# A change to a kernel

A Trainium2 kernel in Tile. Each change is traced through the code before it is run; then its result is given, and at the end why.

## The inputs

From the reference program:

~~~python
D_MODEL = 2048
BATCH = 1
SEQ = 256
DEPTH = 2
DEC_BATCH = 1
DEC_SEQ = 32
PAST_LEN = 256
CHUNK = 64
Q_BLOCK = 128
N_MIXERS = 2
N_RG = (DEPTH + 1) // 2
N_ATTN = DEPTH // 2
D_RNN = D_MODEL
RG_BLOCKS = 16
RG_BLK = D_RNN // RG_BLOCKS
RG_CONV_W = 4
RG_C = 8.0
N_HEADS = 8
HEAD_DIM = D_MODEL // (2 * N_HEADS)
D_ATT = 2 * N_HEADS * HEAD_DIM
D_FF = 5632
FFN_CONV_W = 3
EPS = 1e-6
NEG_INF = -1e30
kernel_name = "hybrid_rglru_diffattn_convffn_stream_step"
_drawn_inputs = setup_inputs
def setup_inputs(seed: int = 0) -> dict:
    key = jax.random.key(seed)
    ks = jax.random.split(key, 32)
    f32 = jnp.float32
    nrm = lambda k, shape, s: jax.random.normal(k, shape, f32) * s
    u_lam = jax.random.uniform(ks[13], (N_RG, D_RNN), f32, minval=0.9, maxval=0.999)
    return {
        "x_prompt": nrm(ks[0], (BATCH, SEQ, D_MODEL), 1.0),
        "x_sample": nrm(ks[1], (DEC_BATCH, DEC_SEQ, D_MODEL), 1.0),
        "state_rglru_conv": nrm(ks[2], (N_RG, DEC_BATCH, RG_CONV_W - 1, D_RNN), 1.0),
        "state_rglru_h": nrm(ks[3], (N_RG, DEC_BATCH, D_RNN), 0.5),
        "cache_attn_k": nrm(ks[4], (N_ATTN, DEC_BATCH, PAST_LEN, 2 * N_HEADS, HEAD_DIM), 1.0),
        "cache_attn_v": nrm(ks[5], (N_ATTN, DEC_BATCH, PAST_LEN, N_HEADS, 2 * HEAD_DIM), 1.0),
        "state_ffn_conv": nrm(ks[6], (DEPTH, DEC_BATCH, FFN_CONV_W - 1, 2 * D_FF), 1.0),
        "rg_norm": 1.0 + nrm(ks[7], (N_RG, D_MODEL), 0.02),
        "rg_w_in": nrm(ks[8], (N_RG, D_MODEL, 2 * D_RNN), D_MODEL ** -0.5),
        "rg_conv_w": nrm(ks[9], (N_RG, RG_CONV_W, D_RNN), RG_CONV_W ** -0.5),
        "rg_conv_b": nrm(ks[10], (N_RG, D_RNN), 0.01),
        "rg_gate_w": nrm(ks[11], (N_RG, RG_BLOCKS, RG_BLK, 2 * RG_BLK), RG_BLK ** -0.5),
        "rg_gate_b": nrm(ks[12], (N_RG, RG_BLOCKS, 2 * RG_BLK), 0.01),
        "rg_log_lambda": jnp.log(u_lam) - jnp.log1p(-u_lam),
        "rg_w_out": nrm(ks[14], (N_RG, D_RNN, D_MODEL), D_RNN ** -0.5),
        "at_norm": 1.0 + nrm(ks[15], (N_ATTN, D_MODEL), 0.02),
        "at_w_qkv": nrm(ks[16], (N_ATTN, D_MODEL, 3 * D_ATT), D_MODEL ** -0.5),
        "at_lambda": nrm(ks[17], (N_ATTN, 4, HEAD_DIM), 0.1),
        "at_subln": 1.0 + nrm(ks[18], (N_ATTN, 2 * HEAD_DIM), 0.02),
        "at_w_out": nrm(ks[19], (N_ATTN, D_ATT, D_MODEL), D_ATT ** -0.5),
        "ffn_norm": 1.0 + nrm(ks[20], (DEPTH, D_MODEL), 0.02),
        "ffn_w_up": nrm(ks[21], (DEPTH, D_MODEL, 2 * D_FF), D_MODEL ** -0.5),
        "ffn_conv_w": nrm(ks[22], (DEPTH, FFN_CONV_W, 2 * D_FF), FFN_CONV_W ** -0.5),
        "ffn_conv_b": nrm(ks[23], (DEPTH, 2 * D_FF), 0.01),
        "ffn_w_down": nrm(ks[24], (DEPTH, D_FF, D_MODEL), D_FF ** -0.5),
        "final_norm": 1.0 + nrm(ks[25], (D_MODEL,), 0.02),
    }
def setup_inputs(seed=0):
    import zlib
    import numpy as np
    out = dict(_drawn_inputs(seed))
    spreads = {}
    factors = {'rg_gate_b': 8.0,
     'at_norm': 2.732,
     'at_subln': 5.736,
     'ffn_conv_b': 4.666,
     'final_norm': 2.722}
    for name, (base, spread) in spreads.items():
        noise = np.random.default_rng([zlib.crc32(name.encode()), seed]).standard_normal(out[name].shape)
        drawn = base * np.exp(spread * noise) if base else spread * noise
        out[name] = __import__('jax').numpy.asarray(drawn.astype(out[name].dtype))
    for name, factor in factors.items():
        out[name] = (out[name] * factor).astype(out[name].dtype)
    return out
~~~

## The kernel

This version passes the check below.

~~~python
import math
from contextlib import ExitStack
import numpy as np
import concourse.bacc as bacc
import concourse.bass as bass
import concourse.tile as tile
from concourse import bass_utils, mybir
from concourse.masks import make_identity
F32 = mybir.dt.float32
F32R = mybir.dt.float32r
I32 = mybir.dt.int32
AF = mybir.ActivationFunctionType
OP = mybir.AluOpType
AX = mybir.AxisListType
P = 128
D = 2048
NS, NP = 32, 256
T = NS + NP
KC = D // P
DFF = 5632
NF = DFF // P
HALF = NF // 2
NH = 8
EPS = 1e-6
NEG = -1e30
LAM0 = 0.8 - 0.6 * math.exp(-0.3 * 1)
SCALE = 128.0 ** -0.5
REC_W = 296
REC_N = 292
REC_P = 36
UP_W = 292
UP_N = 290
UP_P = 34
RG_COLS = {}
FF_COLS = {}
def _cols(table, parts):
    off = 0
    for name, n in parts:
        table[name] = (off, n)
        off += n
    return off
N_RG = _cols(RG_COLS, [("norm", KC), ("cw", 4 * KC), ("cb", KC), ("gb", 2 * KC), ("ll", KC),
                       ("h0", KC), ("hist", 3 * KC), ("an", KC), ("sub", 2), ("fin", KC)])
N_FF = _cols(FF_COLS, [("n0", KC), ("n1", KC)]
             + [(f"{k}{l}", n * 2 * NF) for l in range(2) for k, n in (("w", 3), ("b", 1), ("h", 2))])
class Stream:
    def __init__(self):
        self.units = []
        self.pending = []
        self.done = set()
        self.seq = 0
    def at(self, due, fn):
        self.pending.append((due, self.seq, fn))
        self.seq += 1
    def chain(self, base, *stages):
        if stages:
            lag, fn = stages[0]
            def run():
                fn()
                self.chain(base, *stages[1:])
            self.at(base + lag, run)
    def run_due(self, now):
        while True:
            ready = [e for e in self.pending if e[0] <= now]
            if not ready:
                return
            e = min(ready, key=lambda a: (a[0], a[1]))
            self.pending.remove(e)
            e[2]()
    def force(self, keys):
        while any(k not in self.done for k in keys):
            e = min(self.pending, key=lambda a: (a[0], a[1]))
            self.pending.remove(e)
            e[2]()
def trunk(ctx, tc, d, prefetch=5, ahead=3):
    nc = tc.nc
    S = Stream()
    const = ctx.enter_context(tc.tile_pool(name="const", bufs=1))
    main = ctx.enter_context(tc.tile_pool(name="main", bufs=1))
    wpool = ctx.enter_context(tc.tile_pool(name="wpool", bufs=4))
    com = ctx.enter_context(tc.tile_pool(name="com", bufs=2))
    pacc = ctx.enter_context(tc.tile_pool(name="pacc", bufs=4, space=bass.MemoryType.PSUM))
    psS = ctx.enter_context(tc.tile_pool(name="psS", bufs=1, space=bass.MemoryType.PSUM))
    psA = ctx.enter_context(tc.tile_pool(name="psA", bufs=2, space=bass.MemoryType.PSUM))
    x = [main.tile([P, T], F32, tag=f"x{c}", name=f"x{c}") for c in range(KC)]
    xh = [main.tile([P, T], F32R, tag=f"xh{c}", name=f"xh{c}") for c in range(KC)]
    xl = [main.tile([P, T], F32R, tag=f"xl{c}", name=f"xl{c}") for c in range(KC)]
    Hh = [main.tile([P, T], F32R, tag=f"Hh{c}", name=f"Hh{c}") for c in range(KC)]
    Hl = [main.tile([P, T], F32R, tag=f"Hl{c}", name=f"Hl{c}") for c in range(KC)]
    crg = const.tile([P, N_RG], F32, tag="crg", name="crg")
    cff = const.tile([P, N_FF], F32, tag="cff", name="cff")
    ones = const.tile([P, P], F32, tag="ones", name="ones")
    ident = const.tile([P, P], F32, tag="ident", name="ident")
    lam = const.tile([P, 4], F32, tag="lam", name="lam")
    spc = const.tile([P, 6, KC], F32, tag="spc", name="spc")
    subc = const.tile([P, 2], F32, tag="subc", name="subc")
    st_conv = const.tile([P, KC, 2, 3], F32, tag="st_conv", name="st_conv")
    st_h = const.tile([P, KC, 2], F32, tag="st_h", name="st_h")
    st_ff = const.tile([P, 2 * NF, 2, 2], F32, tag="st_ff", name="st_ff")
    def rg(name, i, n=1):
        o = RG_COLS[name][0] + i
        return crg[:, o:o + n]
    def ff(name, i, n=1):
        o = FF_COLS[name][0] + i
        return cff[:, o:o + n]
    def r32(t):
        return t.bitcast(F32)
    def split(hi, lo, src):
        nc.scalar.activation(hi, src, AF.Copy)
        nc.vector.tensor_sub(lo, src, r32(hi))
    def norm_hi(c, gcol):
        nc.scalar.activation(xh[c], x[c], AF.Copy, scale=gcol)
    def norm_lo(c, gcol, key):
        nc.vector.scalar_tensor_tensor(xl[c], x[c], gcol, r32(xh[c]), op0=OP.mult, op1=OP.subtract)
        S.done.add((key, c))
    acc_box = {}
    def norm_sq(c, odd=False):
        sq = com.tile([P, T], F32, tag="sq", name="sq", bufs=4)
        nc.scalar.activation(sq, x[c], AF.Square)
        if c == 0:
            acc_box["a"] = com.tile([P, T], F32, tag="ssq", name="ssq", bufs=1)
            nc.gpsimd.tensor_copy(acc_box["a"], sq)
        elif odd:
            if c == 1:
                acc_box["b"] = rgp.tile([P, T], F32, tag="t", name="ssq1", bufs=4)
                nc.vector.tensor_copy(acc_box["b"], sq)
            else:
                nc.vector.tensor_add(acc_box["b"], acc_box["b"], sq)
        elif c == KC - 1:
            acc_box["b"] = sq
        else:
            nc.gpsimd.tensor_add(acc_box["a"], acc_box["a"], sq)
    def rsqrt_steps(total, n, tag, bufs):
        v = com.tile([P, T], F32, tag="nv", name="nv", bufs=1)
        z = com.tile([P, T], F32, tag="nz", name="nz", bufs=1)
        y = com.tile([P, T], F32, tag=tag, name=tag, bufs=bufs)
        def guess():
            nc.vector.tensor_scalar(v, total, 1.0 / n, EPS, op0=OP.mult, op1=OP.add)
            nc.vector.tensor_scalar(y.bitcast(I32), v.bitcast(I32), -0.5, float(0x5F3759DF),
                                    op0=OP.mult, op1=OP.add)
        def cubic():
            nc.vector.tensor_mul(z, y, y)
            nc.vector.tensor_mul(z, z, v)
            nc.vector.scalar_tensor_tensor(z, z, -10.0 / 3.0, z, op0=OP.add, op1=OP.mult)
            nc.vector.scalar_tensor_tensor(y, z, 5.0, y, op0=OP.add, op1=OP.mult)
        def newton():
            nc.vector.tensor_mul(z, y, y)
            nc.vector.scalar_tensor_tensor(z, z, -0.5 * (3.0 / 8.0) ** 3, v, op0=OP.mult, op1=OP.mult)
            nc.vector.scalar_tensor_tensor(y, z, 1.5 * 3.0 / 8.0, y, op0=OP.add, op1=OP.mult)
        return y, guess, cubic, newton
    def rsqrt_row(total, n, tag, bufs):
        y, *steps = rsqrt_steps(total, n, tag, bufs)
        for f in steps:
            f()
        return y
    rb_box = {}
    def norm_row(key):
        ps = psA.tile([P, 512], F32, tag="A", name="ssq_ps")
        nc.tensor.matmul(ps[:, :T], ones, acc_box["a"], start=True, stop=False)
        nc.tensor.matmul(ps[:, :T], ones, acc_box["b"], start=False, stop=True)
        rb_box["r"] = rsqrt_row(ps[:, :T], D, "rb", 1)
        S.done.add((key, "r"))
    def evac_scaled(dst, ps, key):
        S.force([(key, "r")])
        nc.vector.tensor_mul(dst, ps, rb_box["r"][:, :ps.shape[-1]])
    def tile_units(src, m, k0, cuts, hi, lo, need, done, bank=None):
        st = {"ps": None, "bank": bank}
        out = []
        n = sum(cuts)
        a = 0
        for w in cuts:
            ks = list(range(a, a + w))
            out.append(dict(src=src[m, :, (k0 + a) * P:(k0 + a + w) * P], ks=ks, hi=hi, lo=lo, st=st,
                            first=a == 0, last=a + w == n, need=[need(k) for k in ks], done=done,
                            pre=None))
            a += w
        return out
    def phase(tiles, group):
        out = []
        head, rest = tiles[:group], tiles[group:]
        for i in range(max(len(t) for t in head)):
            for t in head:
                if i < len(t):
                    out.append(t[i])
        for t in rest:
            out += t
        S.units += out
        return out
    def residual_done(m, gcol, key, final, late=0):
        def done(i, ps):
            def s1():
                nc.vector.tensor_add(x[m], x[m], ps[:, :T])
                if final is None:
                    return
                if final:
                    norm_sq(m)
                    nc.scalar.activation(x[m], x[m], AF.Copy, scale=gcol)
                    S.done.add((key, m))
                    return
                norm_hi(m, gcol)
                norm_sq(m)
                S.at(i + 2 + late, lambda: norm_lo(m, gcol, key))
            S.at(i + 1, s1)
            if final is not None and m == KC - 1:
                S.at(i + 3, lambda: norm_row(key))
        return done
    rgp_cm = tc.tile_pool(name="rgp", bufs=2)
    rgp = rgp_cm.__enter__()
    pools = {"rg": (rgp_cm, rgp)}
    recbuf = [rgp.tile([P, REC_W], F32, tag=f"rec{i}", name=f"rec{i}", bufs=1) for i in range(2)]
    lamb = rgp.tile([P, 4, P], F32, tag="lamb", name="lamb", bufs=1)
    rgs = {}
    gws = {}
    def gate_weights_load(n):
        raw = rgp.tile([P, 256], F32, tag="gwr", name="gwr")
        nc.sync.dma_start(raw, d["w_gate"][n])
        gws[n] = raw
    def gate_weights_split(n):
        hi = rgp.tile([P, 256], F32R, tag="gwh", name="gwh")
        lo = rgp.tile([P, 256], F32R, tag="gwl", name="gwl")
        split(hi, lo, gws[n])
        gws[n] = (hi, lo)
    def rec_done(n):
        def done(i, ps):
            buf = recbuf[n % 2]
            e = rgs[n] = {}
            k = n % 2
            def s1():
                gate_weights_load(n)
                nc.gpsimd.tensor_copy(buf[:, 0:3], rg("hist", 3 * n, 3))
                S.force([("n0", "r")])
                rb = rb_box["r"]
                nc.vector.tensor_mul(buf[:, 3:35], ps[:, 0:NS], rb[:, 0:NS])
                nc.vector.tensor_mul(buf[:, 39:295], ps[:, NS:T], rb[:, NS:T])
                e["xc"] = rgp.tile([P, REC_N], F32, tag="xc", name="xc", bufs=4)
                nc.scalar.activation(e["xc"], buf[:, 0:REC_N], AF.Identity,
                                     scale=rg("cw", n), bias=rg("cb", n))
                nc.gpsimd.tensor_copy(st_conv[:, n, 0, :], buf[:, 292:295])
                nc.gpsimd.tensor_copy(st_conv[:, n, 1, :], buf[:, 32:35])
            def s2():
                for t in range(1, 4):
                    nc.vector.scalar_tensor_tensor(e["xc"], buf[:, t:t + REC_N], rg("cw", t * KC + n),
                                                   e["xc"], op0=OP.mult, op1=OP.add)
            def s3():
                e["h"] = rgp.tile([P, REC_N], F32R, tag="xch", name="xch")
                nc.scalar.activation(e["h"], e["xc"], AF.Copy)
                gate_weights_split(n)
            def s4():
                e["l"] = rgp.tile([P, REC_N], F32R, tag="xcl", name="xcl")
                nc.vector.tensor_sub(e["l"], e["xc"], r32(e["h"]))
            def s6():
                gp = psS.tile([P, 2, 512], F32, tag="S", name="gate_ps")
                e["gp"] = gp
                wh, wl = gws[n]
                for j in range(2):
                    c0 = j * P
                    o = gp[:, j, :REC_N]
                    nc.tensor.matmul(o, wh[:, c0:c0 + P], e["h"], start=True, stop=False)
                    nc.tensor.matmul(o, wh[:, c0:c0 + P], e["l"], start=False, stop=False)
                    nc.tensor.matmul(o, wl[:, c0:c0 + P], e["h"], start=False, stop=True)
            def s7():
                gp = e["gp"]
                r = rgp.tile([P, REC_N], F32, tag="r", name="r", bufs=2)
                e["i"] = rgp.tile([P, REC_N], F32, tag="ip", name="ip", bufs=4)
                nc.scalar.activation(r, gp[:, 0, :REC_N], AF.Sigmoid, bias=rg("gb", 2 * n))
                nc.scalar.activation(e["i"], gp[:, 1, :REC_N], AF.Sigmoid, bias=rg("gb", 2 * n + 1))
                e["t"] = rgp.tile([P, REC_N], F32, tag="t", name="t", bufs=4)
                nc.scalar.activation(e["t"], r, AF.Tanh, scale=spc[:, 0, n:n + 1])
                e["q"] = rgp.tile([P, REC_N], F32, tag="q", name="q", bufs=2)
                nc.scalar.activation(e["q"], e["t"], AF.Copy, bias=1.0)
                nc.gpsimd.tensor_mul(e["i"], e["i"], e["xc"])
            def s8():
                nc.vector.reciprocal(e["q"], e["q"])
                nc.gpsimd.tensor_mul(e["i"], e["i"], e["q"])
            def s9():
                e["a"] = rgp.tile([P, REC_N], F32, tag="a", name="a", bufs=4)
                nc.scalar.activation(e["a"], e["q"], AF.Copy, scale=2.0, bias=-1.0)
            w = 2 + n if n < 2 else 0
            stages = [(1, s1), (2, s2), (3, s3), (4, s4)]
            stages += [(t + w, f) for t, f in ((6, s6), (7, s7), (8, s8), (9, s9))]
            if k == 1:
                def s10():
                    for q in (n - 1, n):
                        u = rgs[q]
                        nc.scalar.activation(u["t"], u["t"], AF.Sqrt, scale=4.0)
                        nc.gpsimd.tensor_mul(u["i"], u["i"], u["t"])
                def s11(q):
                    def f():
                        u = rgs[q]
                        u["hs"] = rgp.tile([P, T], F32, tag="hs", name="hs", bufs=4)
                        nc.vector.tensor_tensor_scan(u["hs"][:, 0:NS], u["a"][:, 0:NS], u["i"][:, 0:NS],
                                                     rg("h0", q), op0=OP.mult, op1=OP.add)
                        nc.vector.tensor_tensor_scan(u["hs"][:, NS:T], u["a"][:, REC_P:REC_N],
                                                     u["i"][:, REC_P:REC_N], 0.0,
                                                     op0=OP.mult, op1=OP.add)
                        nc.gpsimd.tensor_copy(st_h[:, q, :], u["hs"][:, NS - 1:T:NP])
                        S.done.add(("hs", q))
                    return f
                stages += [(10 + w, s10), (11 + w, s11(n - 1)), (12 + w, s11(n))]
            S.chain(i, *stages)
        return done
    def gate_done(n):
        def done(i, ps):
            e = {}
            k = n % 2
            def s1():
                e["y"] = rgp.tile([P, T], F32, tag="y", name="y", bufs=4)
                evac_scaled(e["y"], ps[:, :T], "n0")
            def s2():
                nc.scalar.activation(e["y"], e["y"], AF.Gelu_apprx_tanh)
            def s3():
                nc.gpsimd.tensor_mul(e["y"], e["y"], rgs[n]["hs"])
            def s4():
                nc.scalar.activation(Hh[n], e["y"], AF.Copy)
            def s5():
                nc.vector.tensor_sub(Hl[n], e["y"], r32(Hh[n]))
                S.done.add(("H0", n))
            w = 0 if k else 2
            S.at(i + 1, s1)
            S.at(i + 2 + w, s2)
            due = [i + 3 + w]
            def poll():
                if ("hs", n) in S.done:
                    s3()
                    S.chain(due[0], (1, s4), (2, s5))
                else:
                    due[0] += 1
                    S.at(due[0], poll)
            S.at(due[0], poll)
        return done
    ffx = {}
    def up_done(l, half, j, branch, pair):
        def done(i, ps):
            f = branch * NF + half * HALF + j
            key = f"n{2 * l + 1}"
            def s1():
                buf = pair.setdefault(("buf", branch), ffx["buf"][ffx["n"] % 3])
                ffx["n"] += 1
                nc.gpsimd.tensor_copy(buf[:, 0:2], ff(f"h{l}", 2 * f, 2))
                S.force([(key, "r")])
                rb = rb_box["r"]
                nc.vector.tensor_mul(buf[:, 2:34], ps[:, 0:NS], rb[:, 0:NS])
                nc.vector.tensor_mul(buf[:, 36:292], ps[:, NS:T], rb[:, NS:T])
                c = pair[branch] = ffx["pool"].tile([P, UP_N], F32, tag=f"c{branch}", name="c")
                nc.scalar.activation(c, buf[:, 0:UP_N], AF.Identity,
                                     scale=ff(f"w{l}", f), bias=ff(f"b{l}", f))
                nc.gpsimd.tensor_copy(st_ff[:, f, 0, :], buf[:, 290:292])
                nc.gpsimd.tensor_copy(st_ff[:, f, 1, :], buf[:, 32:34])
            def s2():
                c, buf = pair[branch], pair[("buf", branch)]
                for t in range(1, 3):
                    nc.vector.scalar_tensor_tensor(c, buf[:, t:t + UP_N], ff(f"w{l}", t * 2 * NF + f), c,
                                                   op0=OP.mult, op1=OP.add)
            def s3():
                nc.scalar.activation(pair[0], pair[0], AF.Gelu_apprx_tanh)
            def s3b():
                h = pair["h"] = ffx["pool"].tile([P, T], F32, tag="h", name="h")
                g, u = pair[0], pair[1]
                nc.vector.tensor_mul(h[:, 0:NS], g[:, 0:NS], u[:, 0:NS])
                nc.vector.tensor_mul(h[:, NS:T], g[:, UP_P:UP_N], u[:, UP_P:UP_N])
                nc.scalar.activation(ffx["h"][j], h, AF.Copy)
            def s4():
                nc.vector.tensor_sub(ffx["l"][j], pair["h"], r32(ffx["h"][j]))
                S.done.add((("up", l, half), j))
            if branch == 0:
                S.chain(i, (1, s1), (2, s2), (3, s3))
            else:
                S.chain(i, (1, s1), (2, s2), (3, s3b), (4, s4))
        return done
    at = {}
    def head_cache_load(h):
        p = at["pool"]
        kr = p.tile([P, 2, NP], F32, tag="kr", name="kr", bufs=1)
        vr = p.tile([P, 2, NP], F32, tag="vr", name="vr", bufs=1)
        nc.sync.dma_start(kr, d["cache_k"][h])
        nc.sync.dma_start(vr, d["cache_v"][h])
        at[("cr", h)] = (kr, vr)
    def head_cache_split(h, nm):
        p = at["pool"]
        w = T if nm == "k" else NP
        hi = p.tile([P, 2, w], F32R, tag=f"c{nm}h", name="ch", bufs=1)
        lo = p.tile([P, 2, w], F32R, tag=f"c{nm}l", name="cl", bufs=1)
        split(hi[:, :, 0:NP], lo[:, :, 0:NP], at[("cr", h)][nm == "v"])
        at[("c" + nm, h)] = (hi, lo)
    def qk_done(h, which, j):
        def done(i, ps):
            e = {}
            def s1():
                if which == "q" and j == 0:
                    head_cache_load(h)
                p = at["pool"]
                e["f"] = p.tile([P, T], F32, tag="qkf", name="qkf", bufs=3)
                evac_scaled(e["f"], ps[:, :T], "n2")
                e["h"] = p.tile([P, T], F32R, tag=f"{which}h{j}", name="qkh", bufs=1)
                nc.scalar.activation(e["h"], e["f"], AF.Copy)
            def s2():
                p = at["pool"]
                e["l"] = p.tile([P, T], F32R, tag=f"{which}l{j}", name="qkl", bufs=1)
                nc.vector.tensor_sub(e["l"], e["f"], r32(e["h"]))
                at[(which, h, j)] = (e["h"], e["l"])
                if which == "k":
                    ckh, ckl = at[("ck", h)]
                    nc.scalar.activation(ckh[:, j, NP:T], e["f"][:, 0:NS], AF.Copy)
                    nc.vector.tensor_sub(ckl[:, j, NP:T], e["f"][:, 0:NS], r32(ckh)[:, j, NP:T])
                if which == "q" and j == 1:
                    head_cache_split(h, "k")
            S.chain(i, (1, s1), (2, s2))
            if which == "k":
                S.at(i + 3, lambda: nc.sync.dma_start(d["o_k"][2 * h + j], e["f"]))
                if j == 1:
                    lags = (5, 6, 8, 11, 12) if h < NH - 1 else (4, 5, 6, 8, 9)
                    S.chain(i, *[(t, lambda f=f: f(h)) for t, f in
                                 zip(lags, (scores, softmax, combine, probs_t, probs_lo))])
                    S.at(i + 3, lambda: head_cache_split(h, "v"))
        return done
    def mm3(o, a, b, start=True, stop=True):
        (ah, al), (bh, bl) = a, b
        nc.tensor.matmul(o, ah, bh, start=start, stop=False)
        nc.tensor.matmul(o, ah, bl, start=False, stop=False)
        nc.tensor.matmul(o, al, bh, start=False, stop=stop)
    def cut(pair, *sl):
        return tuple(t[sl] for t in pair)
    def scores(h):
        al = slice(None)
        sp = psS.tile([P, 2, 512], F32, tag="S", name="sc_ps")
        at[("sp", h)] = sp
        at[("ss", h)] = []
        for j in range(2):
            q, k = at[("q", h, j)], at[("k", h, j)]
            mm3(sp[:, j, 0:128], cut(q, al, slice(32, 160)), cut(k, al, slice(32, 160)))
            mm3(sp[:, j, 128:384], cut(q, al, slice(160, 288)), cut(k, al, slice(32, 288)))
            ss = psA.tile([P, 512], F32, tag="A", name="ss_ps")
            ck = cut(at[("ck", h)], al, j)
            mm3(ss[:, 0:T], cut(q, al, slice(0, 128)), ck)
            at[("ss", h)].append(ss)
        nc.vector.memset(sp[0:64, :, 64:128], NEG)
        nc.vector.memset(sp[0:64, :, 320:384], NEG)
    def softmax(h):
        p = at["pool"]
        sp, ss = at[("sp", h)], at[("ss", h)]
        mx = p.tile([P, 6], F32, tag="mx", name="mx")
        sm = p.tile([P, 6], F32, tag="sm", name="sm")
        mxs = p.tile([P, 2], F32, tag="mxs", name="mxs")
        sms = p.tile([P, 2], F32, tag="sms", name="sms")
        nc.vector.tensor_reduce(mx[:, 0:2], sp[:, :, 0:128], axis=AX.X, op=OP.max)
        nc.vector.tensor_reduce(mx[:, 2:4], sp[:, :, 128:384], axis=AX.X, op=OP.max)
        nc.vector.tensor_scalar(mx[:, 0:4], mx[:, 0:4], -SCALE, None, op0=OP.mult)
        for j in range(2):
            nc.vector.tensor_reduce(mxs[0:NS, j:j + 1], ss[j][0:NS, 0:T], axis=AX.X, op=OP.max)
        nc.vector.tensor_scalar(mxs[0:NS], mxs[0:NS], -SCALE, None, op0=OP.mult)
        pp = p.tile([P, 2, 384], F32, tag="pp", name="pp", bufs=1)
        pps = p.tile([P, 2, T], F32, tag="pps", name="pps", bufs=1)
        for b, (lo, hi) in enumerate(((0, 128), (128, 384))):
            for j in range(2):
                c = 2 * b + j
                nc.scalar.activation(pp[:, j, lo:hi], sp[:, j, lo:hi], AF.Exp, scale=SCALE,
                                     bias=mx[:, c:c + 1], accum_out=sm[:, c:c + 1])
        for j in range(2):
            nc.scalar.activation(pps[0:NS, j, :], ss[j][0:NS, 0:T], AF.Exp, scale=SCALE,
                                 bias=mxs[0:NS, j:j + 1], accum_out=sms[0:NS, j:j + 1])
        at[("p", h)] = (pp, pps, sm, sms)
    def combine(h):
        pp, pps, sm, sms = at[("p", h)]
        nc.vector.reciprocal(sm[:, 0:4], sm[:, 0:4])
        nc.vector.reciprocal(sms[0:NS], sms[0:NS])
        for c in (1, 3):
            nc.vector.tensor_scalar(sm[:, c:c + 1], sm[:, c:c + 1], lam[:, 3:4], None, op0=OP.mult)
        nc.vector.tensor_scalar(sms[0:NS, 1:2], sms[0:NS, 1:2], lam[0:NS, 3:4], None, op0=OP.mult)
        for b, (lo, hi) in enumerate(((0, 128), (128, 384))):
            nc.vector.tensor_scalar(pp[:, 0, lo:hi], pp[:, 0, lo:hi], sm[:, 2 * b:2 * b + 1], None,
                                    op0=OP.mult)
            nc.vector.scalar_tensor_tensor(pp[:, 0, lo:hi], pp[:, 1, lo:hi], sm[:, 2 * b + 1:2 * b + 2],
                                           pp[:, 0, lo:hi], op0=OP.mult, op1=OP.add)
        nc.vector.tensor_scalar(pps[0:NS, 0, :], pps[0:NS, 0, :], sms[0:NS, 0:1], None, op0=OP.mult)
        nc.vector.scalar_tensor_tensor(pps[0:NS, 0, :], pps[0:NS, 1, :], sms[0:NS, 1:2],
                                       pps[0:NS, 0, :], op0=OP.mult, op1=OP.add)
    def probs_t(h):
        p = at["pool"]
        pp, pps = at[("p", h)][:2]
        tp = psA.tile([P, 512], F32, tag="A", name="pt_ps")
        for b in range(2):
            nc.tensor.transpose(tp[:, 32 * b:32 * b + 32], pps[0:NS, 0, 128 * b:128 * b + 128],
                                ident[0:NS, 0:NS])
        for b in range(3):
            nc.tensor.transpose(tp[:, 64 + 128 * b:192 + 128 * b], pp[:, 0, 128 * b:128 * b + 128], ident)
        nc.tensor.transpose(tp[0:NS, 448:480], pps[0:NS, 0, 256:288], ident[0:NS, 0:NS])
        hi = p.tile([P, 480], F32R, tag="pth", name="pth", bufs=1)
        lo = p.tile([P, 480], F32R, tag="ptl", name="ptl", bufs=1)
        nc.scalar.activation(hi[:, 0:448], tp[:, 0:448], AF.Copy)
        nc.scalar.activation(hi[0:NS, 448:480], tp[0:NS, 448:480], AF.Copy)
        at[("pt", h)] = (hi, lo, tp)
    def probs_lo(h):
        hi, lo, tp = at[("pt", h)]
        nc.vector.tensor_sub(lo[:, 0:448], tp[:, 0:448], r32(hi)[:, 0:448])
        nc.vector.tensor_sub(lo[0:NS, 448:480], tp[0:NS, 448:480], r32(hi)[0:NS, 448:480])
        S.done.add(("pt", h))
    def v_done(h, e_):
        def done(i, ps):
            def s1():
                f = at["pool"].tile([P, T], F32, tag="vf", name="vf")
                evac_scaled(f, ps[:, :T], "n2")
                at[("vf", h, e_)] = f
            def s2():
                p = at["pool"]
                tp = psS.tile([P, 2, 512], F32, tag="S", name="vt_ps")
                for z in range(2):
                    f = at[("vf", h, z)]
                    nc.tensor.transpose(tp[:, 0, 128 * z:128 * z + 128], f[:, 32:160], ident)
                    nc.tensor.transpose(tp[:, 0, 256 + 128 * z:384 + 128 * z], f[:, 160:288], ident)
                    nc.tensor.transpose(tp[0:NS, 1, 128 * z:128 * z + 128], f[:, 0:32], ident)
                vh, vl = (p.tile([P, 512], F32R, tag="vp" + z, name="vp", bufs=1) for z in "hl")
                sh, sl = (p.tile([P, 256], F32R, tag="vs" + z, name="vs", bufs=1) for z in "hl")
                nc.scalar.activation(vh, tp[:, 0, :], AF.Copy)
                nc.scalar.activation(sh[0:NS], tp[0:NS, 1, 0:256], AF.Copy)
                nc.vector.tensor_sub(vl, tp[:, 0, :], r32(vh))
                nc.vector.tensor_sub(sl[0:NS], tp[0:NS, 1, 0:256], r32(sh)[0:NS])
                at[("v", h)] = (vh, vl)
                at[("vs", h)] = (sh, sl)
            S.at(i + 1, s1)
            S.at(i + 3, lambda: nc.sync.dma_start(d["o_v"][2 * h + e_], at[("vf", h, e_)]))
            if e_ == 1:
                lags = (4, 9, 11) if h < NH - 1 else (2, 6, 7)
                S.chain(i, (lags[0], s2), (lags[1], lambda: av(h)), (lags[2], lambda: subln(h, i + lags[2])))
        return done
    def av(h):
        S.force([("pt", h)])
        p = at["pool"]
        pt = at[("pt", h)][:2]
        cv = at[("cv", h)]
        al = slice(None)
        at[("o", h)] = []
        sqs = []
        for e_ in range(2):
            c = slice(128 * e_, 128 * e_ + 128)
            o = psA.tile([P, 512], F32, tag="A", name="o_ps")
            v0 = cut(at[("v", h)], al, slice(128 * e_, 128 * e_ + 128))
            v1 = cut(at[("v", h)], al, slice(256 + 128 * e_, 384 + 128 * e_))
            vs = cut(at[("vs", h)], slice(0, NS), c)
            mm3(o[:, 0:32], cut(cv, al, 0, c), cut(pt, al, slice(0, 32)), stop=False)
            mm3(o[:, 0:32], cut(cv, al, 1, c), cut(pt, al, slice(32, 64)), start=False, stop=False)
            mm3(o[:, 0:32], vs, cut(pt, slice(0, NS), slice(448, 480)), start=False)
            mm3(o[:, 32:288], v0, cut(pt, al, slice(64, 320)), stop=False)
            mm3(o[:, 160:288], v1, cut(pt, al, slice(320, 448)), start=False)
            sq = p.tile([P, T], F32, tag="osq", name="osq")
            nc.scalar.activation(sq, o[:, :T], AF.Square)
            os_ = p.tile([P, T], F32, tag="os", name="os")
            nc.scalar.activation(os_, o[:, :T], AF.Copy, scale=subc[:, e_:e_ + 1])
            at[("o", h)].append(os_)
            sqs.append(sq)
        nc.gpsimd.tensor_add(sqs[0], sqs[0], sqs[1])
        at[("osq", h)] = sqs[0]
    def subln(h, now):
        ps = psA.tile([P, 512], F32, tag="A", name="osq_ps")
        nc.tensor.matmul(ps[:, :T], ones, at[("osq", h)], start=True, stop=True)
        r, *steps = rsqrt_steps(ps[:, :T], 256, "ro", 1)
        def out():
            for e_ in range(2):
                nc.vector.tensor_mul(at[("o", h)][e_], at[("o", h)][e_], r)
                nc.scalar.activation(Hh[2 * h + e_], at[("o", h)][e_], AF.Copy)
        def out_lo():
            for e_ in range(2):
                c = 2 * h + e_
                nc.vector.tensor_sub(Hl[c], at[("o", h)][e_], r32(Hh[c]))
                S.done.add(("H1", c))
        steps += [out, out_lo]
        steps[0]()
        lags = (1, 2, 4, 5) if h < NH - 1 else (1, 2, 3, 4)
        S.chain(now, *zip(lags, steps[1:]))
    def need_of(key):
        return lambda k: (key, k)
    order = [("r", 0), ("r", 1), ("g", 0), ("g", 1), ("r", 2), ("r", 3)]
    for n in range(4, KC, 2):
        order += [("r", n), ("r", n + 1), ("g", n - 2), ("g", n - 1)]
    order += [("g", KC - 2), ("g", KC - 1)]
    tiles = [tile_units(d["w_in"], n + (KC if w == "r" else 0), 0, [8, 8] if n >= 2 else [2, 2, 4, 8], xh, xl, need_of("n0"),
                        rec_done(n) if w == "r" else gate_done(n)) for w, n in order]
    phase(tiles, 4)
    def open_pool(name, old):
        def f():
            if old:
                cm = pools.pop(old)[0]
                cm.__exit__(None, None, None)
            cm = tc.tile_pool(name=name, bufs=2)
            pools[name] = (cm, cm.__enter__())
        return f
    phase([tile_units(d["w_rg_out"], m, 0, [8, 8], Hh, Hl, need_of("H0"),
                           residual_done(m, ff("n0", m), "n1", False)) for m in range(KC)], 4)
    def ffn(l, nkey_next, gnext, final, old):
        name = f"ffn{l}"
        def begin():
            open_pool(name, old)()
            p = pools[name][1]
            ffx["pool"] = p
            ffx["n"] = 0
            ffx["h"] = Hh + [p.tile([P, T], F32R, tag=f"Hh{c}", name="Hhx", bufs=1) for c in range(KC, HALF)]
            ffx["l"] = Hl + [p.tile([P, T], F32R, tag=f"Hl{c}", name="Hlx", bufs=1) for c in range(KC, HALF)]
            ffx["buf"] = [p.tile([P, UP_W], F32, tag=f"up{c}", name=f"up{c}", bufs=1) for c in range(3)]
            for b in ffx["buf"]:
                nc.gpsimd.memset(b[:, 34:36], 0.0)
        for half in range(2):
            tiles = []
            for j in range(HALF):
                pair = {}
                for br in range(2):
                    m = br * NF + half * HALF + j
                    tiles.append(tile_units(d[f"w_up{l}"], m, 0, [8, 8], xh, xl, need_of(f"n{2 * l + 1}"),
                                            up_done(l, half, j, br, pair)))
            us = phase(tiles, 4 if half == 0 else 1)
            if half == 0:
                us[0]["pre"] = begin
            hi, lo = LazyList(ffx, "h"), LazyList(ffx, "l")
            phase([tile_units(d[f"w_dn{l}"], m, half * HALF, [8, 7, 7], hi, lo, need_of(("up", l, half)),
                              residual_done(m, gnext(m), nkey_next, None if half == 0 else final))
                   for m in range(KC)], 4)
    class LazyList:
        def __init__(self, box, key):
            self.box, self.key = box, key
        def __getitem__(self, i):
            return self.box[self.key][i]
    ffn(0, "n2", lambda m: rg("an", m), False, "rg")
    def attn_begin():
        nc.scalar.dma_start(d["o_ffn0"], st_ff.rearrange("p f s r -> p (f s r)"))
        open_pool("attn", "ffn0")()
        at["pool"] = pools["attn"][1]
    tiles = []
    for h in range(NH):
        for w, base in (("q", 0), ("k", KC)):
            for j in range(2):
                tiles.append(tile_units(d["w_qkv"], base + 2 * h + j, 0, [8, 8], xh, xl, need_of("n2"),
                                        qk_done(h, w, j)))
        for e_ in range(2):
            tiles.append(tile_units(d["w_qkv"], 2 * KC + 2 * h + e_, 0, [8, 8], xh, xl, need_of("n2"),
                                    v_done(h, e_)))
    ua = phase(tiles, 4)
    ua[0]["pre"] = attn_begin
    phase([tile_units(d["w_at_out"], m, 0, [8, 4, 4] if m < 6 else [8, 8], Hh, Hl, need_of("H1"),
                      residual_done(m, ff("n1", m), "n3", False, 5 + m if m < 6 else 0), m - 4 if m in (4, 5) else None)
           for m in range(KC)], 6)
    ffn(1, "n4", lambda m: rg("fin", m), True, "attn")
    S.at(len(S.units) - 3 * KC + 8,
         lambda: nc.sync.dma_start(d["o_ffn1"], st_ff.rearrange("p f s r -> p (f s r)")))
    units = S.units
    def load(u, raw=None):
        n = len(u["ks"]) * P
        u["raw"] = raw or wpool.tile([P, 1024], F32, tag="wr", name="wr", bufs=4)
        nc.sync.dma_start(u["raw"][:, :n], u["src"])
    def cut_hi(u):
        n = len(u["ks"]) * P
        u["wh"] = wpool.tile([P, 1024], F32R, tag="wh", name="wh")
        nc.scalar.activation(u["wh"][:, :n], u["raw"][:, :n], AF.Copy)
    def cut_lo(u):
        n = len(u["ks"]) * P
        u["wl"] = wpool.tile([P, 1024], F32R, tag="wl", name="wl")
        nc.vector.tensor_sub(u["wl"][:, :n], u["raw"][:, :n], r32(u["wh"])[:, :n])
    def cutw(u):
        cut_hi(u)
        cut_lo(u)
    nc.vector.memset(ones, 1.0)
    for b in recbuf:
        nc.gpsimd.memset(b, 0.0)
    def load_x(a, b):
        for c in range(a, b):
            nc.sync.dma_start(x[c], d["x"][c])
    def split_x(a, b):
        for c in range(a, b):
            norm_hi(c, rg("norm", c))
            norm_lo(c, rg("norm", c), "n0")
    def square_x(a, b):
        for c in range(a, b):
            norm_sq(c, odd=c % 2 == 1)
    nc.sync.dma_start(crg, d["p_rg"])
    for i in range(12):
        tag = "hs" if i < 4 else "y"
        load(units[i], rgp.tile([P, T], F32, tag=tag, name="w0", bufs=4) if i < 8 else None)
        if i in (0, 4, 8):
            load_x(i // 2, max(i, 2))
    load_x(8, KC)
    make_identity(nc, ident)
    cutw(units[0])
    split_x(0, 2)
    for u in units[1:4]:
        cutw(u)
    def side_loads():
        nc.sync.dma_start(cff, d["p_ff"])
        nc.sync.dma_start(lamb, d["p_lam"].partition_broadcast(P))
    def coef():
        l = rg("ll", 0, KC)
        o, e, s, s2, q, _ = (spc[:, i, :] for i in range(6))
        nc.scalar.activation(e, l, AF.Abs)
        nc.scalar.activation(e, e, AF.Exp, scale=-1.0)
        nc.gpsimd.tensor_scalar(s, e, 2.0, None, op0=OP.add)
        nc.vector.reciprocal(s, s)
        nc.gpsimd.tensor_mul(s, s, e)
        nc.gpsimd.tensor_mul(s2, s, s)
        nc.gpsimd.memset(q, 1.0 / 17)
        for k in range(7, -1, -1):
            nc.gpsimd.tensor_mul(q, q, s2)
            nc.gpsimd.tensor_scalar(q, q, 1.0 / (2 * k + 1), None, op0=OP.add)
        nc.gpsimd.tensor_mul(q, q, s)
        nc.gpsimd.tensor_scalar(q, q, 8.0, None, op0=OP.mult)
        nc.gpsimd.tensor_scalar(o, l, -4.0, 0.0, op0=OP.mult, op1=OP.max)
        nc.gpsimd.tensor_add(o, o, q)
    def lam_setup():
        pr = lamb[:, 0:4:2, :]
        nc.vector.tensor_mul(pr, lamb[:, 0:4:2, :], lamb[:, 1:4:2, :])
        nc.vector.tensor_reduce(lam[:, 0:2], pr, axis=AX.X, op=OP.add)
        nc.scalar.activation(lam[:, 0:2], lam[:, 0:2], AF.Exp)
        nc.vector.tensor_sub(lam[:, 2:3], lam[:, 1:2], lam[:, 0:1])
        nc.vector.tensor_scalar(lam[:, 3:4], lam[:, 2:3], -LAM0, None, op0=OP.add)
        nc.vector.tensor_scalar(subc, rg("sub", 0, 2), 1.0 - LAM0, None, op0=OP.mult)
    for t, c, n in ((1, 2, 2), (3, 4, 2), (5, 6, 2), (7, 8, 4), (9, 12, 4)):
        S.at(t, lambda c=c, n=n: split_x(c, c + n))
    for t, c, n in ((6, 0, 4), (8, 4, 4), (10, 8, 4), (11, 12, 4)):
        S.at(t, lambda c=c, n=n: square_x(c, c + n))
    S.at(13, lambda: norm_row("n0"))
    S.at(14, coef)
    S.at(24, side_loads)
    S.at(40, lam_setup)
    rg_end = 72 + 14
    def rg_states():
        nc.scalar.dma_start(d["o_conv"], st_conv.rearrange("p c s r -> p (c s r)"))
        nc.scalar.dma_start(d["o_h"], st_h.rearrange("p c s -> p (c s)"))
    S.at(rg_end, rg_states)
    spare = {}
    dma_ptr, cut_ptr = 12, 4
    for i, u in enumerate(units):
        while dma_ptr < len(units) and dma_ptr <= i + prefetch:
            load(units[dma_ptr])
            dma_ptr += 1
        cuts = units[cut_ptr:i + ahead + 1]
        cut_ptr += len(cuts)
        for c in cuts:
            cut_hi(c)
        S.run_due(i)
        for c in cuts:
            cut_lo(c)
        if u["pre"]:
            u["pre"]()
        S.force(u["need"])
        if u["first"]:
            bank = u["st"]["bank"]
            if bank is None:
                u["st"]["ps"] = pacc.tile([P, 512], F32, tag="acc", name="acc")
            else:
                if bank == 0:
                    spare["ps"] = psS.tile([P, 2, 512], F32, tag="S", name="spare")
                u["st"]["ps"] = spare["ps"][:, bank, :]
        ps = u["st"]["ps"]
        nk = len(u["ks"])
        for z, k in enumerate(u["ks"]):
            o = ps[:, :T]
            wh, wl = u["wh"][:, z * P:(z + 1) * P], u["wl"][:, z * P:(z + 1) * P]
            h, lo = u["hi"][k], u["lo"][k]
            nc.tensor.matmul(o, wh, h, start=u["first"] and z == 0, stop=False)
            nc.tensor.matmul(o, wh, lo, start=False, stop=False)
            nc.tensor.matmul(o, wl, h, start=False, stop=u["last"] and z == nk - 1)
        if u["last"]:
            u["done"](i, ps)
    S.run_due(10 ** 9)
    rb = rb_box["r"]
    for c in range(KC):
        eng = nc.gpsimd if c % 3 == 2 else nc.vector
        eng.tensor_mul(x[c], x[c], rb)
        nc.sync.dma_start(d["y"][c], x[c])
    for cm, _ in list(pools.values())[::-1]:
        cm.__exit__(None, None, None)
def build(arrays, outs):
    nc = bacc.Bacc("TRN2", target_bir_lowering=False, num_devices=1)
    d = {}
    for k, a in arrays.items():
        d[k] = nc.dram_tensor(k, a.shape, mybir.dt.from_np(a.dtype), kind="ExternalInput").ap()
    for k, s in outs.items():
        d[k] = nc.dram_tensor(k, s, F32, kind="ExternalOutput").ap()
    with tile.TileContext(nc) as tc, ExitStack() as ctx:
        with tc.manual_schedule():
            trunk(ctx, tc, d)
    nc.finalize()
    return nc
def vec(a):
    a = a.reshape(-1, a.shape[-1] // P, P)
    return a.transpose(2, 0, 1).reshape(P, -1)
def rows(a):
    a = a.reshape(a.shape[0], -1, P)
    return a.transpose(2, 1, 0).reshape(P, -1)
def weight(a):
    k, m = a.shape
    return np.ascontiguousarray(
        a.reshape(k // P, P, m // P, P).transpose(2, 1, 0, 3)).reshape(m // P, P, k)
def kernel(x_prompt, x_sample, state_rglru_conv, state_rglru_h, cache_attn_k, cache_attn_v,
           state_ffn_conv, rg_norm, rg_w_in, rg_conv_w, rg_conv_b, rg_gate_w, rg_gate_b,
           rg_log_lambda, rg_w_out, at_norm, at_w_qkv, at_lambda, at_subln, at_w_out,
           ffn_norm, ffn_w_up, ffn_conv_w, ffn_conv_b, ffn_w_down, final_norm):
    g = {k: np.asarray(v) for k, v in locals().items()}
    a = {}
    xt = np.concatenate([g["x_sample"][0], g["x_prompt"][0]], axis=0)
    a["x"] = np.ascontiguousarray(xt.T).reshape(KC, P, T)
    a["p_rg"] = np.ascontiguousarray(np.concatenate([
        vec(g["rg_norm"]), vec(g["rg_conv_w"][0]), vec(g["rg_conv_b"]),
        rows(g["rg_gate_b"][0].reshape(KC, 2, P).transpose(1, 0, 2).reshape(2, D)),
        vec(g["rg_log_lambda"]), vec(g["state_rglru_h"][0]), rows(g["state_rglru_conv"][0, 0]),
        vec(g["at_norm"]), vec(g["at_subln"]), vec(g["final_norm"][None])], axis=1))
    parts = [vec(g["ffn_norm"][0:1]), vec(g["ffn_norm"][1:2])]
    for l in range(2):
        parts += [vec(g["ffn_conv_w"][l]), vec(g["ffn_conv_b"][l:l + 1]), rows(g["state_ffn_conv"][l, 0])]
    a["p_ff"] = np.ascontiguousarray(np.concatenate(parts, axis=1))
    a["p_lam"] = np.ascontiguousarray(g["at_lambda"][0])
    a["w_gate"] = np.ascontiguousarray(g["rg_gate_w"][0])
    a["w_in"] = weight(g["rg_w_in"][0])
    a["w_rg_out"] = weight(g["rg_w_out"][0])
    a["w_qkv"] = weight(g["at_w_qkv"][0])
    a["w_at_out"] = weight(g["at_w_out"][0])
    for l in range(2):
        a[f"w_up{l}"] = weight(g["ffn_w_up"][l])
        a[f"w_dn{l}"] = weight(g["ffn_w_down"][l])
    a["cache_k"] = np.ascontiguousarray(
        g["cache_attn_k"][0, 0].reshape(NP, NH, 2, P).transpose(1, 3, 2, 0))
    a["cache_v"] = np.ascontiguousarray(
        g["cache_attn_v"][0, 0].reshape(2, P, NH, 256).transpose(2, 1, 0, 3))
    outs = {"y": (KC, P, T), "o_conv": (P, KC * 6), "o_h": (P, KC * 2), "o_k": (2 * NH, P, T),
            "o_v": (2 * NH, P, T), "o_ffn0": (P, 8 * NF), "o_ffn1": (P, 8 * NF)}
    nc = build(a, outs)
    res = bass_utils.run_bass_kernel_spmd(nc, [a], core_ids=[0]).results[0]
    r = {k: np.asarray(res[k]) for k in outs}
    y = r["y"].reshape(D, T).T
    conv = r["o_conv"].reshape(P, KC, 2, 3).transpose(2, 3, 1, 0).reshape(2, 1, 1, 3, D)
    hst = r["o_h"].reshape(P, KC, 2).transpose(2, 1, 0).reshape(2, 1, 1, D)
    k = r["o_k"].reshape(D, T).T
    v = r["o_v"].reshape(D, T).T
    fc = np.stack([r[f"o_ffn{l}"].reshape(P, 2 * NF, 2, 2).transpose(2, 3, 1, 0).reshape(2, 2, 2 * DFF)
                   for l in range(2)])
    c = np.ascontiguousarray
    return (c(y[NS:][None]), c(y[:NS][None]),
            c(conv[0]), c(hst[1]), c(k[NS:].reshape(1, 1, NP, 2 * NH, P)),
            c(v[NS:].reshape(1, 1, NP, NH, 256)), c(fc[:, 0][:, None]),
            c(conv[1]), c(hst[0]), c(k[:NS].reshape(1, 1, NS, 2 * NH, P)),
            c(v[:NS].reshape(1, 1, NS, NH, 256)), c(fc[:, 1][:, None]))
~~~

## The check

Each version is built for the chip and then run in the instruction-level simulator with its race detector on. The run must end, and the outputs must be finite and agree with the reference within bounds. A version can fail by a data race, a semaphore race, a deadlock, NaN or inf, wrong values, a read of memory that it has not written, or a refusal by the build. The simulator fills memory that was never written with NaN and refuses most reads of bytes that still belong to an earlier tile. Tile gives a tile its slot at its first write; tiles of one tag take their slots in the order in which the code first writes them, while other ready work may be reordered; a deadlock over slots is found when the kernel is built.

## Change 1, to the kernel above

~~~diff
--- before.py
+++ after.py
@@ -297,7 +297,7 @@
                         S.done.add(("hs", q))
                     return f
                 stages += [(10 + w, s10), (11 + w, s11(n - 1)), (12 + w, s11(n))]
-            S.chain(i, *stages)
+            S.chain(i + (1 if n < 2 else 0), *stages)
         return done
     def gate_done(n):
         def done(i, ps):
@@ -668,21 +668,6 @@
     def square_x(a, b):
         for c in range(a, b):
             norm_sq(c, odd=c % 2 == 1)
-    nc.sync.dma_start(crg, d["p_rg"])
-    for i in range(12):
-        tag = "hs" if i < 4 else "y"
-        load(units[i], rgp.tile([P, T], F32, tag=tag, name="w0", bufs=4) if i < 8 else None)
-        if i in (0, 4, 8):
-            load_x(i // 2, max(i, 2))
-    load_x(8, KC)
-    make_identity(nc, ident)
-    cutw(units[0])
-    split_x(0, 2)
-    for u in units[1:4]:
-        cutw(u)
-    def side_loads():
-        nc.sync.dma_start(cff, d["p_ff"])
-        nc.sync.dma_start(lamb, d["p_lam"].partition_broadcast(P))
     def coef():
         l = rg("ll", 0, KC)
         o, e, s, s2, q, _ = (spc[:, i, :] for i in range(6))
@@ -700,6 +685,22 @@
         nc.gpsimd.tensor_scalar(q, q, 8.0, None, op0=OP.mult)
         nc.gpsimd.tensor_scalar(o, l, -4.0, 0.0, op0=OP.mult, op1=OP.max)
         nc.gpsimd.tensor_add(o, o, q)
+    nc.sync.dma_start(crg, d["p_rg"])
+    for i in range(12):
+        tag = "hs" if i < 4 else "y"
+        load(units[i], rgp.tile([P, T], F32, tag=tag, name="w0", bufs=4) if i < 8 else None)
+        if i in (0, 4, 8):
+            load_x(i // 2, max(i, 2))
+    load_x(8, KC)
+    make_identity(nc, ident)
+    cutw(units[0])
+    split_x(0, 2)
+    for u in units[1:4]:
+        cutw(u)
+    coef()
+    def side_loads():
+        nc.sync.dma_start(cff, d["p_ff"])
+        nc.sync.dma_start(lamb, d["p_lam"].partition_broadcast(P))
     def lam_setup():
         pr = lamb[:, 0:4:2, :]
         nc.vector.tensor_mul(pr, lamb[:, 0:4:2, :], lamb[:, 1:4:2, :])
@@ -708,12 +709,11 @@
         nc.vector.tensor_sub(lam[:, 2:3], lam[:, 1:2], lam[:, 0:1])
         nc.vector.tensor_scalar(lam[:, 3:4], lam[:, 2:3], -LAM0, None, op0=OP.add)
         nc.vector.tensor_scalar(subc, rg("sub", 0, 2), 1.0 - LAM0, None, op0=OP.mult)
-    for t, c, n in ((1, 2, 2), (3, 4, 2), (5, 6, 2), (7, 8, 4), (9, 12, 4)):
+    for t, c, n in ((1, 2, 2), (3, 4, 2), (5, 6, 2), (7, 8, 4), (8, 12, 4)):
         S.at(t, lambda c=c, n=n: split_x(c, c + n))
-    for t, c, n in ((6, 0, 4), (8, 4, 4), (10, 8, 4), (11, 12, 4)):
+    for t, c, n in ((10, 0, 4), (11, 4, 4), (12, 8, 4), (13, 12, 4)):
         S.at(t, lambda c=c, n=n: square_x(c, c + n))
-    S.at(13, lambda: norm_row("n0"))
-    S.at(14, coef)
+    S.at(14, lambda: norm_row("n0"))
     S.at(24, side_loads)
     S.at(40, lam_setup)
     rg_end = 72 + 14
~~~

### Trace

1. The diff, hunk by hunk.
 - `S.chain(i + (1 if n < 2 else 0), *stages)`: the `rec_done` stages of n=0 and n=1 come one unit later. This touches, among others, tags `xc`, `xch`, `r`, `t`, `a` and PSUM tag `S`.
 - The prologue moves below `coef`, and `coef()` is called after `cutw(units[1:4])`. This touches `crg` and `spc`.
 - The split of x12..15 moves from 9 to 8, the squares from 6/8/10/11 to 10/11/12/13, `norm_row("n0")` from 13 to 14, and `S.at(14, coef)` goes.

2. Does early `coef` read unwritten bytes? It reads `rg("ll", 0, KC)` of `crg`, written by the first DMA, and Tile orders that read. `spc` planes 0 to 4 are each written before use: `e` by Abs, `s` from `e`, `q` by memset. The first outside reader is `spc[:, 0, n:n + 1]` in `s7`, much later. This closes.

3. Unit numbers. The first four tiles r0, r1, g0, g1 have cuts [2,2,4,8] and are interleaved, so they fill units 0..15 and end at 12, 13, 14, 15. Then r2 is units 16,17 and r3 is 18,19. Units 12..15 need x8..15; splits due at 7 and 8 are earlier. Closed.

4. Is the norm row ready for `s1`? r0 ends at 12, its base is now 13, and `s1` is due at 14. `norm_row` is also due at 14 with a smaller sequence number, and `run_due` takes the smaller first. The last squares run at 13. `acc_box["b"]` takes a slot of tag `t`; the first `e["t"]` comes at 22. The `acc` banks: unit 16 takes r0's bank, whose readers are emitted at 14; unit 18 takes r1's, read at 15. These close.

5. Stage times after the change.
 - n=0: base 13, w=2: `s6` 21, `s7` 22.
 - n=1: base 14, w=3: `s4` 18, `s6` 23, `s7` 24.
 - n=2: i=17, base 17, w=0: `s4` 21, `s6` 23, `s7` 24.
 So n=1 and n=2 have `s6` at the same unit. Within 23, n=1 goes first (queued at 18 against 21).

6. Can two `s6` share one unit? `psS` has bufs=1, and `s6` writes `gp = psS.tile([P, 2, 512], F32, tag="S", name="gate_ps")`. The first matmul of n=2 must wait until n=1's tile is released, that is, until both Sigmoids of n=1's `s7` have read it. Those are emitted at unit 24.

7. What stands ahead of that `s7` on ScalarE? At i=24 the loop runs `cuts = units[cut_ptr:i + ahead + 1]`, which is unit 27, and calls `cut_hi` before `S.run_due(i)`. `cut_hi` writes a new `wh` tile; `wpool` has bufs=4, so unit 27 takes unit 23's slot. That slot frees after unit 23's matmuls, which read `u["wh"]`.

8. Where are unit 23's matmuls? They are emitted at i=23 after `S.run_due(23)`, hence behind n=2's `s6` on TensorE. The Trainium skill's PSUM page states that matmuls start and complete in program order and that ScalarE's queue is strict FIFO. The cycle: n=2 `s6` waits for n=1 `s7`; that sits behind `cut_hi(27)`; that waits for unit 23's matmuls; those sit behind n=2 `s6`.

9. Did the old timing have this ring? Before, n=1 had `s6` at 22 and `s7` at 23, n=2 `s6` at 23. Even if n=2's `s6` (queued at 21) precedes n=1's `s7` (queued at 22), `s7` stands behind only `cut_hi(26)`, which needs unit 22, whose matmuls precede that `s6`. No ring there; the one-unit shift carries `s7` past `cut_hi(27)`.

10. Could the order be loosened? The body is under `with tc.manual_schedule():`, which suggests the written order per engine. If the builder moved unit 23's matmuls ahead of the blocked `s6`, the ring would open; the printed lines do not show that. Unit 23 itself needs no result of the gate matmuls.

11. Weighing. The moved `coef`, splits, squares and norm row all close on order of first write. The slot ring on tag `S` against tag `wh` at units 23/24 depends on fixed counts and not on timing. The forecast is a deadlock over slots, expected at build; the remaining doubt is reordering.

Verdict before the run: it deadlocks (chance of passing: 10 in 100).

### Result

The version deadlocked.

~~~text
DeadlockException: Deadlock detected!
Tile gate_ps_970 (needed by I-971, InstMatmult from kernel.py::258) is waiting for a slot of tag 'S' of pool 'psS' (bufs=1); all of that tag's slots are held by gate_ps_963.
Tile wh_1012 (needed by I-1013, InstActivation from kernel.py::650) is waiting for a slot of tag 'wh' (without tag= or offset=, a tile's tag is its name) of pool 'wpool' (bufs=4); all of that tag's slots are held by wh_818, wh_864, wh_906, wh_961.
Tile wr_1124 (needed by I-1125, InstDMACopy from kernel.py::646) is waiting for a slot of tag 'wr' (without tag= or offset=, a tile's tag is its name) of pool 'wpool' (bufs=4); all of that tag's slots are held by wr_1010, wr_1078, wr_904, wr_959.
If the tiles on a line above must be live at the same time, raise bufs= for their tag or give some of them another tag.
  line 821, in kernel: nc = build(a, outs)
  line 774, in build: with tile.TileContext(nc) as tc, ExitStack() as ctx:
~~~

## Trying a fix

Step 8 found it: gate_ps_970 is n=2's, gate_ps_963 n=1's, wh_1012 unit 27's and wh_818 unit 23's; wr_1124 is a follower. The `S.chain` base shift must spare `s6` to `s9`, so `w` gives the unit back and `s1` to `s4` stay late.

~~~diff
--- before.py
+++ after.py
@@ -276,5 +276,5 @@
                 e["a"] = rgp.tile([P, REC_N], F32, tag="a", name="a", bufs=4)
                 nc.scalar.activation(e["a"], e["q"], AF.Copy, scale=2.0, bias=-1.0)
-            w = 2 + n if n < 2 else 0
+            w = 1 + n if n < 2 else 0
             stages = [(1, s1), (2, s2), (3, s3), (4, s4)]
             stages += [(t + w, f) for t, f in ((6, s6), (7, s7), (8, s8), (9, s9))]
~~~

For n=0, `s6` returns to 20; for n=1, `s6` and `s7` return to 22 and 23, so `s7` stands behind `cut_hi` of unit 26, which needs only unit 22's matmuls. `s4` at 17 and 18 still precedes `s6`. At 20, n=0's `s6` is queued before n=2's `s3`, so the two slots of `xch` and `gwh` free in order. The remaining risk is a later fault from the moved `coef` or squares that this deadlock hid. Chance of passing: 91 in 100.

The patched version passed the check.

The run confirms that no slot ring remains and that the hidden fault the forecast allowed for did not appear; the patched version was not run on a chip. The patch cures the fault, giving up only the later gate stages. "spare `s6` to `s9`" is short: `w` also moves `s10` and both `s11`. "needs only unit 22's matmuls" is false: unit 22's `cut_lo` also reads that `wh` tile. Removing the base shift is another place, untested.

## Why change 1 failed

The rule is the slot rule the check states, joined to the written order per engine that `with tc.manual_schedule():` keeps: under it, the reader that frees a one-slot tag must not stand behind work that waits on instructions queued after the tag's next user. Before the change, n=1's `s7` at 23 stood behind `cut_hi` of unit 26, whose slot came from unit 22, with its matmuls ahead of n=2's `s6`.

On a chip. The build stops while the instructions are being ordered, so no program exists and nothing reaches a chip.

The trace in hindsight. The forecast was right, by the real cause. Steps 5 to 8 decided it, and they hold: two `s6` at unit 23, one slot of `S`, and `cut_hi` of unit 27 ahead of n=1's `s7`.

Step 10 rested on a guess: that `with tc.manual_schedule():` "suggests the written order per engine". The result settles that doubt for these instructions: unit 23's matmuls were not moved ahead of the blocked gate matmuls. The third waiting tile, of tag `wr`, was not foreseen; it is a consequence. No second fault was named, and the patched version passed.

To carry over. When a change shifts the stage times of a software-pipelined loop, recount where the next user of a full tag's slot now comes ahead of the reader that frees the slot, and whether that reader stands on its engine behind work that waits on instructions queued after that next user.
